# Retuning when and how fast the convolution branch is interleaved with the dense projections of each layer

A Trainium2 kernel in Tile, reviewed for correctness before it was run.

## The reference

~~~python
import jax
import jax.numpy as jnp
from jax import lax
import numpy as np
D_MODEL = 1024
BATCH = 1
SEQ = 256
DEPTH = 2
N_META = 16
EPS = 1e-6
GATE_CLAMP = 1.0 - 1e-6
CONV_DIM = D_MODEL // 2
CONV_K = 31
MLA_HEADS = D_MODEL // 128
Q_RANK = D_MODEL // 4
KV_RANK = D_MODEL // 8
NOPE_DIM = 64
ROPE_DIM = 32
V_DIM = 64
QK_DIM = NOPE_DIM + ROPE_DIM
ROPE_BASE = 10000.0
Q_BLOCK = 128
HGRN_HEADS = D_MODEL // 256
HGRN_DK = 128
HGRN_DV = (D_MODEL // 2) // HGRN_HEADS
HGRN_CHUNK = 64
D_FF = 4 * D_MODEL
N_BRANCH = 3
SPLIT_SIZES = (
    2 * CONV_DIM,
    Q_RANK,
    KV_RANK,
    ROPE_DIM,
    HGRN_HEADS * HGRN_DK,
    HGRN_HEADS * HGRN_DK,
    HGRN_HEADS * HGRN_DV,
    HGRN_HEADS * HGRN_DV,
    N_BRANCH * D_MODEL,
)
SPLIT_POINTS = tuple(int(s) for s in np.cumsum(SPLIT_SIZES)[:-1])
N_IN = int(sum(SPLIT_SIZES))
kernel_name = 'hybrid_conv_mla_hgrn2_block'
def rms_norm(x, g):
    xf = x.astype(jnp.float32)
    y = xf * lax.rsqrt(jnp.mean(xf * xf, axis=-1, keepdims=True) + EPS)
    return (y * g.astype(jnp.float32)).astype(x.dtype)
def layer_norm(x, g, b):
    xf = x.astype(jnp.float32)
    mu = jnp.mean(xf, axis=-1, keepdims=True)
    xc = xf - mu
    y = xc * lax.rsqrt(jnp.mean(xc * xc, axis=-1, keepdims=True) + EPS)
    return (y * g.astype(jnp.float32) + b.astype(jnp.float32)).astype(x.dtype)
def apply_rope(x, cos, sin):
    half = ROPE_DIM // 2
    xf = x.astype(jnp.float32)
    x1, x2 = xf[..., :half], xf[..., half:]
    out = jnp.concatenate([x1 * cos - x2 * sin, x1 * sin + x2 * cos], axis=-1)
    return out.astype(x.dtype)
def conv_module(u, conv_w, conv_b, ln_g, ln_b, w_proj):
    a, gt = jnp.split(u, 2, axis=-1)
    h = a * jax.nn.sigmoid(gt)
    h = lax.conv_general_dilated(
        h, conv_w[:, None, :].astype(h.dtype), window_strides=(1,), padding=[(CONV_K - 1, 0)],
        dimension_numbers=('NWC', 'WIO', 'NWC'), feature_group_count=CONV_DIM) + conv_b
    h = jax.nn.silu(layer_norm(h, ln_g, ln_b))
    return h @ w_proj
def causal_block_attention(q, k, v):
    B, L, H, Dq = q.shape
    n_blk = -(-L // Q_BLOCK)
    Lp = n_blk * Q_BLOCK
    qp = jnp.pad(q, ((0, 0), (0, Lp - L), (0, 0), (0, 0)))
    qb = qp.reshape(B, n_blk, Q_BLOCK, H, Dq).transpose(1, 0, 2, 3, 4)
    starts = jnp.arange(n_blk, dtype=jnp.int32) * Q_BLOCK
    k_pos = jnp.arange(L, dtype=jnp.int32)
    scale = Dq ** -0.5
    def one_block(args):
        q_blk, start = args
        s = jnp.einsum('bqhd,bkhd->bhqk', q_blk, k).astype(jnp.float32) * scale
        q_pos = start + jnp.arange(Q_BLOCK, dtype=jnp.int32)
        mask = k_pos[None, :] <= q_pos[:, None]
        s = jnp.where(mask, s, -1e30)
        p = jax.nn.softmax(s, axis=-1).astype(v.dtype)
        return jnp.einsum('bhqk,bkhd->bqhd', p, v)
    ob = lax.map(one_block, (qb, starts))
    return ob.transpose(1, 0, 2, 3, 4).reshape(B, Lp, H, V_DIM)[:, :L]
def mla(c_q, c_kv, k_rope, cos, sin, q_a_g, w_uq, kv_a_g, w_ukv, q_norm_g, k_norm_g, w_proj):
    B, L = c_q.shape[:2]
    q = (rms_norm(c_q, q_a_g) @ w_uq).reshape(B, L, MLA_HEADS, QK_DIM)
    kv = (rms_norm(c_kv, kv_a_g) @ w_ukv).reshape(B, L, MLA_HEADS, NOPE_DIM + V_DIM)
    k_nope, v = kv[..., :NOPE_DIM], kv[..., NOPE_DIM:]
    k_r = jnp.broadcast_to(k_rope[:, :, None, :], (B, L, MLA_HEADS, ROPE_DIM))
    k = jnp.concatenate([k_nope, k_r], axis=-1)
    q = rms_norm(q, q_norm_g)
    k = rms_norm(k, k_norm_g)
    q = jnp.concatenate([q[..., :NOPE_DIM], apply_rope(q[..., NOPE_DIM:], cos, sin)], axis=-1)
    k = jnp.concatenate([k[..., :NOPE_DIM], apply_rope(k[..., NOPE_DIM:], cos, sin)], axis=-1)
    o = causal_block_attention(q, k, v)
    return o.reshape(B, L, MLA_HEADS * V_DIM) @ w_proj
def hgrn2(q, f_raw, i, g, lb, norm_g, w_proj):
    B, L = q.shape[:2]
    f32 = jnp.float32
    lbf = lb.astype(f32)
    fr = f_raw.astype(f32)
    k = (1.0 - lbf) * jax.nn.sigmoid(-fr)
    log_f = jnp.log1p(-jnp.minimum(k, GATE_CLAMP))
    v = jax.nn.silu(i.astype(f32))
    qf = q.astype(f32)
    pad_front = (-N_META) % HGRN_CHUNK
    pad_back = (-(pad_front + L)) % HGRN_CHUNK
    pads = ((0, 0), (pad_front, pad_back), (0, 0))
    qf, k, v, log_f = [jnp.pad(a, pads) for a in (qf, k, v, log_f)]
    Lp = L + pad_front + pad_back
    nc = Lp // HGRN_CHUNK
    def to_chunks(a, d):
        return a.reshape(B, nc, HGRN_CHUNK, HGRN_HEADS, d).transpose(1, 0, 3, 2, 4)
    qc, kc, lfc = to_chunks(qf, HGRN_DK), to_chunks(k, HGRN_DK), to_chunks(log_f, HGRN_DK)
    vc = to_chunks(v, HGRN_DV)
    causal = jnp.tril(jnp.ones((HGRN_CHUNK, HGRN_CHUNK), dtype=bool))[:, :, None]
    def chunk_step(S, inp):
        q_c, k_c, v_c, lf_c = inp
        b = jnp.cumsum(lf_c, axis=2)
        o_inter = jnp.einsum('bhtk,bhkv->bhtv', q_c * jnp.exp(b), S)
        diff = b[:, :, :, None, :] - b[:, :, None, :, :]
        decay = jnp.where(causal, jnp.exp(jnp.where(causal, diff, 0.0)), 0.0)
        A = jnp.einsum('bhtk,bhtsk,bhsk->bhts', q_c, decay, k_c)
        o_intra = jnp.einsum('bhts,bhsv->bhtv', A, v_c)
        b_last = b[:, :, -1:, :]
        S_new = jnp.exp(b_last[:, :, 0, :])[..., None] * S + jnp.einsum(
            'bhsk,bhsv->bhkv', k_c * jnp.exp(b_last - b), v_c)
        return S_new, o_inter + o_intra
    S0 = jnp.zeros((B, HGRN_HEADS, HGRN_DK, HGRN_DV), f32)
    _, oc = lax.scan(chunk_step, S0, (qc, kc, vc, lfc))
    o = oc.transpose(1, 0, 3, 2, 4).reshape(B, Lp, HGRN_HEADS, HGRN_DV)[:, pad_front:pad_front + L]
    o = o * lax.rsqrt(jnp.mean(o * o, axis=-1, keepdims=True) + EPS)
    o = o.reshape(B, L, HGRN_HEADS * HGRN_DV) * norm_g.astype(f32)
    o = (o * jax.nn.silu(g.astype(f32))).astype(q.dtype)
    return o @ w_proj
def setup_inputs(seed: int = 0) -> dict:
    key = jax.random.key(seed)
    ks = iter(jax.random.split(key, 32))
    def nrm(shape, scale):
        return jax.random.normal(next(ks), shape, jnp.float32) * scale
    def gain(shape):
        return 1.0 + 0.1 * nrm(shape, 1.0)
    D = D_MODEL
    return {
        'x': nrm((BATCH, SEQ, D), 1.0),
        'meta': nrm((N_META, D), 1.0),
        'norm1_g': gain((DEPTH, D)),
        'w_in': nrm((DEPTH, D, N_IN), D ** -0.5),
        'conv_w': nrm((DEPTH, CONV_K, CONV_DIM), CONV_K ** -0.5),
        'conv_b': nrm((DEPTH, CONV_DIM), 0.02),
        'conv_ln_g': gain((DEPTH, CONV_DIM)),
        'conv_ln_b': nrm((DEPTH, CONV_DIM), 0.02),
        'w_conv_out': nrm((DEPTH, CONV_DIM, D), CONV_DIM ** -0.5),
        'q_a_norm_g': gain((DEPTH, Q_RANK)),
        'w_uq': nrm((DEPTH, Q_RANK, MLA_HEADS * QK_DIM), Q_RANK ** -0.5),
        'kv_a_norm_g': gain((DEPTH, KV_RANK)),
        'w_ukv': nrm((DEPTH, KV_RANK, MLA_HEADS * (NOPE_DIM + V_DIM)), KV_RANK ** -0.5),
        'q_norm_g': gain((DEPTH, QK_DIM)),
        'k_norm_g': gain((DEPTH, QK_DIM)),
        'w_attn_out': nrm((DEPTH, MLA_HEADS * V_DIM, D), (MLA_HEADS * V_DIM) ** -0.5),
        'hgrn_lb_logits': nrm((DEPTH, HGRN_HEADS * HGRN_DK), 1.0),
        'hgrn_norm_g': gain((DEPTH, HGRN_HEADS * HGRN_DV)),
        'w_hgrn_out': nrm((DEPTH, HGRN_HEADS * HGRN_DV, D), (HGRN_HEADS * HGRN_DV) ** -0.5),
        'w_out': nrm((DEPTH, D, D), D ** -0.5),
        'norm2_g': gain((DEPTH, D)),
        'w_ff1': nrm((DEPTH, D, D_FF), D ** -0.5),
        'w_ff2': nrm((DEPTH, D_FF, D), D_FF ** -0.5),
    }
def reference(x, meta, norm1_g, w_in, conv_w, conv_b, conv_ln_g, conv_ln_b, w_conv_out,
              q_a_norm_g, w_uq, kv_a_norm_g, w_ukv, q_norm_g, k_norm_g, w_attn_out,
              hgrn_lb_logits, hgrn_norm_g, w_hgrn_out, w_out, norm2_g, w_ff1, w_ff2):
    B = x.shape[0]
    D = D_MODEL
    x = jnp.concatenate([jnp.broadcast_to(meta[None].astype(x.dtype), (B, N_META, D)), x], axis=1)
    L = x.shape[1]
    half = ROPE_DIM // 2
    pos = jnp.arange(L, dtype=jnp.float32)
    inv_freq = ROPE_BASE ** (-jnp.arange(half, dtype=jnp.float32) / half)
    ang = pos[:, None] * inv_freq[None, :]
    cos = jnp.cos(ang)[None, :, None, :]
    sin = jnp.sin(ang)[None, :, None, :]
    p_lb = jax.nn.softmax(hgrn_lb_logits.astype(jnp.float32), axis=0)
    lower_bounds = jnp.cumsum(p_lb, axis=0) - p_lb[0:1]
    for l in range(DEPTH):
        h = rms_norm(x, norm1_g[l])
        u = h @ w_in[l]
        (u_conv, c_q, c_kv, k_rope, hq, hf, hi, hg, u_gate) = jnp.split(u, SPLIT_POINTS, axis=-1)
        y_a = conv_module(u_conv, conv_w[l], conv_b[l], conv_ln_g[l], conv_ln_b[l], w_conv_out[l])
        y_b = mla(c_q, c_kv, k_rope, cos, sin, q_a_norm_g[l], w_uq[l], kv_a_norm_g[l], w_ukv[l],
                  q_norm_g[l], k_norm_g[l], w_attn_out[l])
        y_c = hgrn2(hq, hf, hi, hg, lower_bounds[l], hgrn_norm_g[l], w_hgrn_out[l])
        gates = jax.nn.sigmoid(u_gate).reshape(B, L, N_BRANCH, D)
        mix = gates[:, :, 0] * y_a + gates[:, :, 1] * y_b + gates[:, :, 2] * y_c
        x = x + mix @ w_out[l]
        h2 = rms_norm(x, norm2_g[l])
        x = x + jnp.square(jax.nn.relu(h2 @ w_ff1[l])) @ w_ff2[l]
    return x[:, N_META:]
_drawn_inputs = setup_inputs
def setup_inputs(seed=0):
    import zlib
    import numpy as np
    out = dict(_drawn_inputs(seed))
    spreads = {}
    factors = {'conv_b': 3.347,
     'conv_ln_b': 6.706,
     'q_a_norm_g': 4.802,
     'kv_a_norm_g': 2.855,
     'q_norm_g': 4.829,
     'k_norm_g': 5.112}
    for name, (base, spread) in spreads.items():
        noise = np.random.default_rng([zlib.crc32(name.encode()), seed]).standard_normal(out[name].shape)
        drawn = base * np.exp(spread * noise) if base else spread * noise
        out[name] = jnp.asarray(drawn.astype(out[name].dtype))
    for name, factor in factors.items():
        out[name] = (out[name] * factor).astype(out[name].dtype)
    return out
~~~

## The kernel before

This version passed the check below.

Parts that the change does not touch are left out, as marked.

~~~python
from contextlib import ExitStack, contextmanager
import numpy as np
import concourse.bass as bass
import concourse.tile as tile
from concourse import mybir
from concourse._compat import with_exitstack
from concourse.masks import make_identity
F32 = mybir.dt.float32
F32R = mybir.dt.float32r
BF16 = mybir.dt.bfloat16
U8 = mybir.dt.uint8
AF = mybir.ActivationFunctionType
ALU = mybir.AluOpType
AX = mybir.AxisListType
P = 128
D = 1024
SEQ = 256
NM = 16
L = SEQ + NM
DEPTH = 2
EPS = 1e-6
CLAMP = 1.0 - 1e-6
KD = D // P
CT = 4
CK = 31
NH = 8
NOPE = 64
ROPE = 32
QK = NOPE + ROPE
VD = 64
HH = 4
FF = 4 * D
KF = FF // P
AHEAD = 500
NGATE = 15
NLAT = 8
BRANCHES = (1, 2, 0)
ORDER = "cffiiggccc"
WIN = (0, NM, NM + P)
WROWS = (NM, P, P)
N_HEAD_TILES = 28
C_CONV, C_CQ, C_CKV, C_KR = 0, 1024, 1280, 1408
C_HQ, C_HF, C_HI, C_HG, C_GATE = 1440, 1952, 2464, 2976, 3488
# ... lines 44 to 55 left out
PP = {}
# ... lines 57 to 61 left out
NPP = _n
NHALF = PP["n1g"][0]
CC = {}
# ... lines 65 to 69 left out
NCC = _n
@with_exitstack
def block_kernel(ctx, tc, xT_d, pp_d, cc_d, win_d, wuq_d, wukv_d, wbr_d, wout_d, wff1_d, wff2_d, out_d):
    nc = tc.nc
    pe, act, dve, pool = nc.tensor, nc.scalar, nc.vector, nc.gpsimd
    MUL, ADD, SUB = ALU.mult, ALU.add, ALU.subtract
    const = ctx.enter_context(tc.tile_pool(name="const", bufs=1))
    resid = ctx.enter_context(tc.tile_pool(name="resid", bufs=1))
    wsp = ctx.enter_context(tc.tile_pool(name="wsp", bufs=3))
    actp = ctx.enter_context(tc.tile_pool(name="actp", bufs=2))
    small = ctx.enter_context(tc.tile_pool(name="small", bufs=4))
    ps_acc = ctx.enter_context(tc.tile_pool(name="ps_acc", bufs=2, space=bass.MemoryType.PSUM))
    ps_mx = ctx.enter_context(tc.tile_pool(name="ps_mx", bufs=2, space=bass.MemoryType.PSUM))
    ps_hx = ctx.enter_context(tc.tile_pool(name="ps_hx", bufs=2, space=bass.MemoryType.PSUM))
    ps_pt = ctx.enter_context(tc.tile_pool(name="ps_pt", bufs=1, space=bass.MemoryType.PSUM))
    ps_sm = ctx.enter_context(tc.tile_pool(name="ps_sm", bufs=1, space=bass.MemoryType.PSUM))
    def fetch(src, n=1024):
        raw = wsp.tile([P, 1024], F32, name="wraw", tag="wraw")
        nc.sync.dma_start(out=raw[:, :n], in_=src[:, :n])
        return raw
    xT = resid.tile([P, KD, L], F32, name="xT")
    pp = const.tile([P, DEPTH, NPP], F32, name="pp")
# ... lines 92 to 97 left out
    pph = const.tile([P, DEPTH, NHALF], F32, name="pph")
    dve.tensor_scalar(out=pph, in0=pp[:, :, :NHALF], scalar1=0.5, scalar2=None, op0=MUL)
    ident = const.tile([P, P], F32, name="ident")
    make_identity(nc, ident)
    ident4 = const.tile([P, ROPE], F32, name="ident4")
    for b in range(4):
        pool.tensor_copy(out=ident4[ROPE * b:ROPE * (b + 1), :], in_=ident[ROPE * b:ROPE * (b + 1), ROPE * b:ROPE * (b + 1)])
    ones = const.tile([P, P], F32, name="ones")
    pool.memset(ones, 1.0)
    pickl = const.tile([P, 2], F32, name="pickl")
# ... lines 108 to 111 left out
    selc = const.tile([P, 32], F32, name="selc")
    pool.memset(selc, 0.0)
    pool.memset(selc[:, 0:1], 1.0 / 512.0)
    mhalf = const.tile([P, 24], F32, name="mhalf")
    pool.memset(mhalf, -0.5)
    omean = const.tile([P, 1], F32, name="omean")
    pool.memset(omean, 1.0 / D)
    sel96 = const.tile([P, 2, 32], F32, name="sel96")
# ... lines 120 to 122 left out
    d0 = const.tile([P, L], F32, name="d0")
# ... lines 124 to 126 left out
    hpad = const.tile([P, CT, CK - 1 + L], F32, name="hpad")
    pool.memset(hpad[:, :, 0:CK - 1], 0.0)
    cs = const.tile([P, L], F32, name="cs")
    rope = const.tile([P, 2, 3, ROPE], F32, name="rope")
    own = const.tile([P, NH], F32, name="own")
    dve.reduce_sum(out=own, in_=ident.rearrange("p (h k) -> p h k", h=NH), axis=AX.X)
    spread8 = const.tile([NM, P], F32, name="spread8")
    pool.tensor_copy(out=spread8.rearrange("p (h k) -> p h k", h=NH), in_=ident[:NM, :NM].unsqueeze(1).broadcast_to([NM, NH, NM]))
    identb = const.tile([P, P], BF16, name="identb")
    causal = const.tile([P, P], BF16, name="causal")
    causal2 = const.tile([P, 2 * (NM + P)], BF16, name="causal2")
    pool.memset(causal2, 0.0)
    zeros = const.tile([P, P], BF16, name="zeros")
    pool.memset(zeros, 0.0)
    masks = const.tile([P, 5 * P], U8, name="masks")
# ... lines 142 to 161 left out
    def psum_acc():
        return ps_acc.tile([P, 512], F32, name="acc", tag="acc")
    def psum_mx():
        return ps_mx.tile([P, 512], F32, name="mx", tag="mx")
    def psum_hx():
        return ps_hx.tile([P, 512], F32, name="hx", tag="hx")
    def psum_pt():
        return ps_pt.tile([P, 512], F32, name="pt", tag="pt")
    def psum_sm():
        return ps_sm.tile([P, 512], F32, name="sm", tag="sm")
    newest = {}
    def piece(src, raw=None):
        with tc.high_priority(offset=AHEAD):
            raw = raw or fetch(src)
            hi = wsp.tile([P, 1024], F32R, name="whi", tag="whi", bufs=4)
            act.copy(out=hi, in_=raw)
            lo = wsp.tile([P, 1024], F32R, name="wlo", tag="wlo", bufs=4)
# ... lines 179 to 188 left out
    def together():
# ... lines 190 to 194 left out
        for a, b in zip(mms, mms[1:]):
            tc.add_manual_dep(b, a.name, mybir.DependencyInfo(mybir.DependencyClass.NoSync, mybir.DependencyReason.DATA),
# ... lines 197 to 200 left out
    def spread_rows(r, dst, wins, t0):
        n = len(wins)
        dg = small.tile([P, 3, P], F32, name="dg", tag="dg", bufs=1)
# ... lines 204 to 209 left out
    WALL = ((0, 0, 128), (NM, 128, 144), (NM + P, 144, 272))
    def rms_spread(sq, wcol, wins, t0, rtile=None):
# ... lines 212 to 216 left out
        me = small.tile([P, 4], F32, name="me", tag="me")
        dve.tensor_scalar(out=me[:, :n], in0=sm[:, :n], scalar1=EPS, scalar2=None, op0=ADD)
        r = rtile if rtile is not None else small.tile([P, 4], F32, name="r", tag="r")
# ... lines 220 to 223 left out
    ssum = resid.tile([P, L], F32, name="ssum")
    wkr = resid.tile([P, KD, ROPE], F32, name="wkr")
    def add_square(dst, x, k):
        if k == 0:
            act.activation(out=dst, in_=x, func=AF.Square)
        else:
            n = x.shape[1]
            q = small.tile([P, L], F32, name="sqx", tag="sqx", bufs=1)
            act.activation(out=q[:, :n], in_=x, func=AF.Square)
            dve.tensor_tensor(out=dst, in0=dst, in1=q[:, :n], op=ADD)
    def scaled_input(l):
        return (actp.tile([P, KD, L], F32R, name="xghi", tag="ahi"), actp.tile([P, KD, L], F32R, name="xglo", tag="alo"))
# ... lines 236 to 240 left out
    lb = const.tile([P, 8, HH], F32, name="lb")
# ... lines 242 to 253 left out
    for l in range(DEPTH):
        last = l == DEPTH - 1
        T0 = NM if last else 0
        N = L - T0
# ... lines 258 to 264 left out
        hhi = actp.tile([P, KD, L], F32R, name="hhi", tag="ahi")
        hlo = actp.tile([P, KD, L], F32R, name="hlo", tag="alo")
        r1 = small.tile([P, 4], F32, name="r1", tag="r1", bufs=1)
# ... lines 268 to 272 left out
        mixer = tc.tile_pool(name=f"mixer{l}", bufs=1)
        mp = mixer.__enter__()
        t4p = tc.tile_pool(name=f"t4_{l}", bufs=7)
        t4 = t4p.__enter__()
        gpool = tc.tile_pool(name=f"gates{l}", bufs=NGATE)
        gp = gpool.__enter__()
        m2pool = tc.tile_pool(name=f"m2_{l}", bufs=1)
        m2p = m2pool.__enter__()
        rowpool = tc.tile_pool(name=f"row_{l}", bufs=1)
        rowp = rowpool.__enter__()
        def unit(name, dt=F32):
            return t4.tile([P, HH, L], dt, name=name, tag="u")
        hwpool = tc.tile_pool(name=f"hw_{l}", bufs=3)
        hwp = hwpool.__enter__()
        def pair(name):
            return hwp.tile([P, 2, L], F32, name=name, tag="hw")
        def half(name, tag, bufs):
            return m2p.tile([P, 512], F32, name=name, tag=tag, bufs=bufs)
        def row(name, tag, bufs):
            return rowp.tile([P, L], F32, name=name, tag=tag, bufs=bufs)
# ... lines 293 to 368 left out
        scr = [actp.tile([P, 2, HH, L], F32, name=f"scr{t}", tag=t) for t in ("ahi", "alo")]
# ... lines 370 to 372 left out
        def latent_steps():
# ... lines 374 to 386 left out
            ra = mp.tile([P, 4, 6], F32, name="ra")
# ... lines 388 to 395 left out
            kr = mp.tile([P, 4, 3, ROPE], F32, name="kr")
            krr = mp.tile([P, 3, 2, ROPE], F32, name="krr")
            dve.tensor_tensor(out=kr[:, 0], in0=sm[:, 32:32 + 3 * ROPE].rearrange("p (w j) -> p w j", w=3),
                              in1=r1[:, 0:3].unsqueeze(2).broadcast_to([P, 3, ROPE]), op=MUL)
            krs = mp.tile([P, 2, 3], F32, name="krs")
# ... lines 401 to 435 left out
            rq = mp.tile([P, 2, 3, NH], F32, name="rq")
# ... lines 437 to 448 left out
            kvm = m2p.tile([P, 2, NH, NM], F32R, name="kvm", tag="k", bufs=3)
# ... lines 450 to 453 left out
            rcs = small.tile([P, 1], F32, name="rcs", tag="rcs")
            dve.tensor_copy(out=rcs, in_=rcm[:, 0:1])
            mla.update(qT=qT, kT=kT, vv=vv, rq=rq)
            for w in range(3):
# ... lines 458 to 476 left out
                ks = small.tile([P, 4, NH], F32, name="ks", tag="ks")
# ... lines 478 to 496 left out
        def attention_steps():
# ... lines 498 to 506 left out
            maxs = {w: small.tile([P, 4, NH], F32, name="mxs", tag="mxs") for w in qtiles}
            metas = {w: small.tile([P, NH, NM], F32, name="pm", tag="pm", bufs=2) for w in (1, 2)}
# ... lines 509 to 634 left out
        def hgrn_steps():
# ... lines 636 to 652 left out
            at[0] = mp.tile([P, NM], F32, name="at0")
            atm = mp.tile([P, SEQ], F32, name="atm")
# ... lines 655 to 659 left out
            et = small.tile([P, 6, HH], F32, name="et", tag="et", bufs=1)
# ... lines 661 to 693 left out
                    dve.tensor_tensor(out=vb(dl), in0=vb(bb2), in1=vb(bb2)[:, :, :, hs - 1:hs].broadcast_to([P, 2, nb, 2 * hs]), op=SUB)
                    act.activation(out=vb(dl)[:, :, :, hs:], in_=vb(dl)[:, :, :, hs:], func=AF.Exp)
                    act.activation(out=vb(dl)[:, :, :, :hs], in_=vb(dl)[:, :, :, :hs], func=AF.Exp, scale=-1.0)
                    qlc = ql[:, :, :nb * hs].rearrange("p h (b n) -> p h b n", n=hs)
                    dve.tensor_tensor(out=qlc, in0=vb(qq2)[:, :, :, hs:], in1=vb(dl)[:, :, :, hs:], op=MUL)
                    dve.tensor_tensor(out=vb(kl)[:, :, :, :hs], in0=vb(kk2)[:, :, :, :hs], in1=vb(dl)[:, :, :, :hs], op=MUL)
                    ps = psum_hx()[:, :256].rearrange("p (w h t) -> p w h t", w=2, h=2)
                    for w in (1, 2):
                        q0 = (WIN[w] - o) // 2
                        for h in range(2):
                            pe.matmul(ps[:, w - 1, h, :], kl[:, h, WIN[w]:WIN[w] + P], ql[:, h, q0:q0 + 64],
                                      start=True, stop=True)
                    for w in (1, 2):
                        dve.copy_predicated(
                            out=flat2(at[w][:, hs2, :]).rearrange("p (b n) -> p b n", n=2 * hs)[:, :, hs:],
                            mask=mask_l[hs].rearrange("p (b n) -> p b n", n=hs),
                            data=flat2(ps[:, w - 1, :, :]).rearrange("p (b n) -> p b n", n=hs))
                    if hs == 8 and not last:
                        ps0 = psum_hx()
                        for h in range(2):
                            pe.matmul(ps0[own32(2 * hp + h), :8], kl[:, h, 0:NM], ql[:, h, 0:8], start=True, stop=True)
                        for h in range(2):
                            o = own32(2 * hp + h)
                            dve.copy_predicated(out=at[0][o, 8:16], mask=mask_l[8][o, o.start // 2:o.start // 2 + 8],
                                                data=ps0[o, 0:8])
                    yield
                q1, k1 = pair("q1"), pair("k1")
                act.activation(out=flat2(q1), in_=flat2(bb2), func=AF.Exp)
                ends = (15, 79, 143, 207, 271)
                for j in (1, 2, 3):
                    dve.tensor_copy(out=et[:, j, hs2], in_=q1[:, :, ends[j]])
                dve.tensor_tensor(out=et[:, 4, hs2], in0=et[:, 1, hs2], in1=et[:, 2, hs2], op=MUL)
                dve.tensor_tensor(out=et[:, 5, hs2], in0=et[:, 4, hs2], in1=et[:, 3, hs2], op=MUL)
                vb = lambda t: t[:, :, NM:].rearrange("p h (b n) -> p h b n", n=64)
                dve.tensor_tensor(out=vb(k1), in0=vb(bb2)[:, :, :, 63:64].broadcast_to([P, 2, 4, 64]), in1=vb(bb2), op=SUB)
                dve.tensor_tensor(out=k1[:, :, :NM], in0=bb2[:, :, NM - 1:NM].broadcast_to([P, 2, NM]), in1=bb2[:, :, :NM], op=SUB)
                act.activation(out=flat2(k1), in_=flat2(k1), func=AF.Exp)
                dve.tensor_tensor(out=flat2(q1), in0=flat2(q1), in1=flat2(qq2), op=MUL)
                dve.tensor_tensor(out=flat2(k1), in0=flat2(k1), in1=flat2(kk2), op=MUL)
                ps = psum_hx()[:, :256].rearrange("p (w h t) -> p w h t", w=2, h=2)
                for w in (1, 2):
                    for h in range(2):
                        pe.matmul(ps[:64, w - 1, h, :], k1[:, h, WIN[w]:WIN[w] + 64], q1[:, h, WIN[w] + 64:WIN[w] + P],
                                  start=True, stop=True)
                for w in (1, 2):
                    act.copy(out=at[w][:64, hs2, 64:], in_=ps[:64, w - 1, :, :])
                yield
                qm = pair("qm")
                bc = lambda j: et[:, j, hs2].unsqueeze(2).broadcast_to([P, 2, 64])
                pool.tensor_copy(out=qm[:, :, 16:80], in_=q1[:, :, 16:80])
                dve.tensor_tensor(out=qm[:, :, 80:144], in0=q1[:, :, 80:144], in1=bc(1), op=MUL)
                dve.tensor_tensor(out=qm[:, :, 144:208], in0=q1[:, :, 144:208], in1=bc(4), op=MUL)
                dve.tensor_tensor(out=qm[:, :, 208:272], in0=q1[:, :, 208:272], in1=bc(5), op=MUL)
                ps = psum_hx()
                with together():
                    for h in range(2):
                        pe.matmul(ps[own32(2 * hp + h), :SEQ], k1[:, h, :NM], qm[:, h, NM:], start=True, stop=True)
                for h in range(2):
                    o = own32(2 * hp + h)
                    act.copy(out=atm[o, :], in_=ps[o, :SEQ])
                dve.tensor_tensor(out=k1[:, :, 16:80], in0=k1[:, :, 16:80], in1=bc(2), op=MUL)
                dve.tensor_tensor(out=q1[:, :, 208:272], in0=q1[:, :, 208:272], in1=bc(3), op=MUL)
                ps = psum_hx()[:, :256].rearrange("p (h t) -> p h t", h=2)
                for h in range(2):
                    pe.matmul(ps[:, h, :], k1[:, h, 16:144], q1[:, h, 144:272], start=True, stop=True)
                act.copy(out=atx[:, hs2, :], in_=ps)
                yield
            yield after("i", HH - 1)
            vtok = {w: half(f"vtok{w}", "h", 6) for w in (1, 2)}
            pss = [psum_hx(), psum_hx(), psum_mx()]
            with together():
                for w in (1, 2):
                    for h in range(HH):
                        pe.transpose(pss[w - 1][:, h * P:(h + 1) * P], vt[:, h, WIN[w]:WIN[w] + P], ident)
                for h in range(HH):
                    pe.matmul(pss[2][own32(h), :P], vt[:, h, :NM], ident, start=True, stop=True)
            for w in (1, 2):
                act.activation(out=vtok[w], in_=pss[w - 1], func=AF.Copy, scale=0.5)
            for h in range(HH):
                act.activation(out=vmeta[own32(h), h * P:(h + 1) * P], in_=pss[2][own32(h), :P], func=AF.Copy, scale=0.5)
            yield
            rp = small.tile([P, 4], F32, name="rp", tag="rp", bufs=1)
            dve.scalar_tensor_tensor(out=rp[:, :3], in0=r1[:, :3], scalar=1.0 / P, in1=r1[:, :3], op0=MUL, op1=MUL)
            ychi = unit("ychi", F32R)
            yclo = unit("yclo", F32R)
            ys[2] = (ychi, yclo)
            for w in qtiles:
                r = rows(w)
                ps = psum_hx()
                with together():
                    if w == 0:
                        pe.matmul(ps[:r], at[0], vmeta, start=True, stop=True)
                    else:
                        pe.matmul(ps, atm[:, WIN[w] - NM:WIN[w] - NM + P], vmeta, start=True, stop=False)
                        for h in range(HH):
                            hc = slice(h * P, (h + 1) * P)
                            pe.matmul(ps[:, hc], at[w][:, h, :], vtok[w][:, hc], start=False, stop=(w == 1 and h == HH - 1))
                        for h in range(HH if w == 2 else 0):
                            hc = slice(h * P, (h + 1) * P)
                            pe.matmul(ps[:, hc], atx[:, h, :], vtok[1][:, hc], start=False, stop=(h == HH - 1))
                yield after("g", HH - 1)
                on = half("on", "k", 3)
                ss = small.tile([P, 3, HH], F32, name="ss", tag="ss")
                act.activation(out=on[:r], in_=ps[:r], func=AF.Square)
                dve.reduce_sum(out=ss[:r, 0, :], in_=on[:r].rearrange("p (h t) -> p h t", h=HH), axis=AX.X)
                dve.tensor_scalar(out=ss[:r, 1, :], in0=ss[:r, 0, :], scalar1=rp[:r, w:w + 1], scalar2=EPS, op0=MUL, op1=ADD)
                pool.tensor_tensor(out=ss[:r, 2, :], in0=ss[:r, 1, :], in1=mhalf[:r, :HH], op=ALU.pow)
                dve.tensor_scalar(out=ss[:r, 2, :], in0=ss[:r, 2, :], scalar1=r1[:r, w:w + 1], scalar2=None, op0=MUL)
                dve.tensor_tensor(out=on[:r].rearrange("p (h t) -> p h t", h=HH),
                                  in0=ps[:r].rearrange("p (h t) -> p h t", h=HH),
                                  in1=ss[:r, 2, :].unsqueeze(2).broadcast_to([r, HH, P]), op=MUL)
                pt = psum_hx().rearrange("p (h t) -> p h t", h=HH)
                for h in range(HH):
                    pe.transpose(pt[:, h, :r], on[:r, h * P:(h + 1) * P], ident[:r, :r])
                yt = by_head(half("yt", "k", 3))
                dve.tensor_tensor(out=yt[:, :, :r], in0=pt[:, :, :r], in1=sgt[:, :, WIN[w]:WIN[w] + r], op=MUL)
                split(ychi[:, :, WIN[w]:WIN[w] + r], yclo[:, :, WIN[w]:WIN[w] + r], yt[:, :, :r])
                yield
        def conv_steps():
            acc = mp.tile([P, CT, L], F32, name="cacc")
            for c in range(CT):
                yield after("a", c)
                a = acc[:, c, :N]
                dve.tensor_scalar(out=a, in0=hpad[:, c, T0:T0 + N], scalar1=hpar(l, "cw", c * CK), scalar2=par(l, "cb", c),
                                  op0=MUL, op1=ADD)
                yield
                for k in range(1, CK):
                    with tc.issue_after(newest["lo"]):
                        dve.scalar_tensor_tensor(out=a, in0=hpad[:, c, T0 + k:T0 + k + N], scalar=hpar(l, "cw", c * CK + k), in1=a,
                                                 op0=MUL, op1=ADD)
                    yield
            def channel_mean(src):
                part = psum_mx()
                with together():
                    for c in (3, 2, 1, 0):
                        pe.matmul(part[32 * c:32 * c + 32, :N], selc, src[:, c, :N], start=True, stop=True)
                t = row("cmean", "mr", 2)
                act.copy(out=t[:, :N], in_=part[:, :N])
                return t
            over = lambda t: t.unsqueeze(1).broadcast_to([P, CT, N])
            mean = channel_mean(acc)
            pm = psum_mx()[:, :N]
            pe.matmul(pm, ones, mean[:, :N], start=True, stop=True)
            csq = unit("csq")
            dve.tensor_tensor(out=acc[:, :, :N], in0=acc[:, :, :N], in1=over(pm), op=SUB)
            act.activation(out=csq[:, :, :N], in_=acc[:, :, :N], func=AF.Square)
            yield
            cw = ((0, 0, 128), (128, 128, 256)) if last else WALL
            rb = rms_spread(channel_mean(csq), ones[:, 0:1], cw, 0)
            dve.tensor_tensor(out=acc[:, :, :N], in0=acc[:, :, :N], in1=over(rb[:, :N]), op=MUL)
            csg2 = unit("csg2")
            yahi = unit("yahi", F32R)
            yalo = unit("yalo", F32R)
            ys[0] = (yahi, yalo)
            yield
            for c in range(CT):
                act.activation(out=csg2[:, c, :N], in_=acc[:, c, :N], func=AF.Tanh, scale=hpar(l, "clg", c), bias=hpar(l, "clb", c))
                dve.tensor_scalar(out=acc[:, c, :N], in0=acc[:, c, :N], scalar1=hpar(l, "clg", c), scalar2=hpar(l, "clb", c),
                                  op0=MUL, op1=ADD)
                dve.scalar_tensor_tensor(out=acc[:, c, :N], in0=csg2[:, c, :N], scalar=1.0, in1=acc[:, c, :N], op0=ADD, op1=MUL)
                split(yahi[:, c, T0:], yalo[:, c, T0:], acc[:, c, :N])
                yield
        gates = {}
        mix = {}
        def gate_tile(i):
            ps = win_acc(N_HEAD_TILES + i, T0)
            gates[i] = gp.tile([P, L], F32, name="gate", tag="gate")
            act.activation(out=gates[i][:, :N], in_=ps[:, :N], func=AF.Tanh, scale=0.5)
        def merge_tile(i):
            b, m = divmod(i, KD)
            yh, yl = ys[BRANCHES[b]]
            if i == 0:
                mix["sum"] = [unit(f"mix{j}") for j in range(2)]
            if i % 2 == 0:
                mix["w"] = piece(wbr_d[l, i // 2])
            bhi, blo = mix["w"]
            ps = (psum_acc, psum_hx, psum_hx)[b]()
            for k in range(4):
                o = (i % 2 * 4 + k) * P
                mm3(ps[:, :N], bhi[:, o:o + P], blo[:, o:o + P], yh[:, k, T0:], yl[:, k, T0:], k == 0, k == 3)
            g, total = gates[i], mix["sum"][m // 4][:, m % 4, :N]
            with tc.high_priority(offset=AHEAD):
                dve.scalar_tensor_tensor(out=total if b == 0 else g[:, :N], in0=g[:, :N], scalar=1.0, in1=ps[:, :N], op0=ADD, op1=MUL)
            if b > 0:
                dve.tensor_tensor(out=total, in0=total, in1=g[:, :N], op=ADD)
            if b == 2:
                if m == 0:
                    mix["hi"] = actp.tile([P, KD, L], F32R, name="mhi", tag="ahi")
                    mix["lo"] = actp.tile([P, KD, L], F32R, name="mlo", tag="alo")
                act.activation(out=mix["hi"][:, m, T0:], in_=total, func=AF.Copy, scale=0.5)
                dve.scalar_tensor_tensor(out=mix["lo"][:, m, T0:], in0=total, scalar=0.5, in1=mix["hi"][:, m, T0:].bitcast(F32),
                                         op0=MUL, op1=SUB)
        dense = [(head_tile, j) for j in range(NLAT, N_HEAD_TILES)] + [(gate_tile, i) for i in range(NGATE)]
        for i in range(3 * KD):
            dense.append((merge_tile, i))
            if i + NGATE < 3 * KD:
                dense.append((gate_tile, i + NGATE))
        head_index = {(t[0], t[1]): j - NLAT for j, t in enumerate(tiles)}
        after = lambda kind, i: head_index[kind, i]
        streams = [(latent_steps(), (2, 1)[l], 250), (hgrn_steps(), (5, 4)[l], (60, 50)[l]),
                   (attention_steps(), (12, 8)[l], (250, 300)[l]), (conv_steps(), (4, 8)[l], (330, 250)[l])]
        done, held = [0] * len(streams), [0] * len(streams)
        needs = {0: 2, KD: 1, 2 * KD: 3}
        for t, (part, i) in enumerate(dense):
            if part is merge_tile and i in needs:
                for _ in streams[needs[i]][0]:
                    pass
            part(i)
            for n, (steps, start, rate) in enumerate(streams):
                while t >= max(start, held[n]) and done[n] < (t - start + 1) * rate // 100:
                    with tc.high_priority(offset=(400, 300, 400, 0)[n]):
                        held[n] = next(steps, None) or 0
                    done[n] += 1
        mhi, mlo = mix["hi"], mix["lo"]
        hwpool.__exit__(None, None, None)
        rowpool.__exit__(None, None, None)
        m2pool.__exit__(None, None, None)
        gpool.__exit__(None, None, None)
        t4p.__exit__(None, None, None)
        mixer.__exit__(None, None, None)
        ffn = tc.tile_pool(name=f"ffn{l}", bufs=1)
        fp = ffn.__enter__()
        xhi = actp.tile([P, KD, L], F32R, name="xhi", tag="ahi")
        xlo = actp.tile([P, KD, L], F32R, name="xlo", tag="alo")
        for c in range(4):
            for s in range(2):
                m = 2 * c + s
                ohi, olo = piece(wout_d[l, m])
                ps = psum_acc() if m % 2 == 0 else psum_hx()
                for k in range(KD):
                    o = k * P
                    mm3(ps[:, :N], ohi[:, o:o + P], olo[:, o:o + P], mhi[:, k, T0:], mlo[:, k, T0:], k == 0, k == KD - 1)
                xm = xT[:, m, T0:]
                dve.tensor_tensor(out=xm, in0=xm, in1=ps[:, :N], op=ADD)
                act.activation(out=xhi[:, m, T0:], in_=xm, func=AF.Copy, scale=par(l, "n2g", m))
                dve.scalar_tensor_tensor(out=xlo[:, m, T0:], in0=xm, scalar=par(l, "n2g", m), in1=xhi[:, m, T0:].bitcast(F32),
                                         op0=MUL, op1=SUB)
                add_square(ssum[:, T0:], xm, m)
        rb2 = psum_mx()
        pe.matmul(rb2[:, :N], ones, ssum[:, T0:], start=True, stop=True)
        r2 = fp.tile([P, L], F32, name="r2")
        dve.tensor_scalar(out=r2[:, :N], in0=rb2[:, :N], scalar1=1.0 / D, scalar2=EPS, op0=MUL, op1=ADD)
        dve.reciprocal(out=r2[:, :N], in_=r2[:, :N])
        fhi = fp.tile([P, KF, L], F32R, name="fhi")
        flo = fp.tile([P, KF, L], F32R, name="flo")
        for c in range(KF // 2):
            for s in range(2):
                m = 2 * c + s
                ahi, alo = piece(wff1_d[l, m])
                ps = psum_acc() if m % 2 == 0 else psum_hx()
                for k in range(KD):
                    o = k * P
                    mm3(ps[:, :N], ahi[:, o:o + P], alo[:, o:o + P], xhi[:, k, T0:], xlo[:, k, T0:], k == 0, k == KD - 1)
                rl = fp.tile([P, L], F32, name="rl", tag="rl", bufs=3)
                act.activation(out=rl[:, :N], in_=ps[:, :N], func=AF.Relu)
                act.activation(out=fhi[:, m, :N], in_=rl[:, :N], func=AF.Square)
                dve.tensor_tensor(out=rl[:, :N], in0=rl[:, :N], in1=rl[:, :N], op=MUL)
                dve.tensor_tensor(out=flo[:, m, :N], in0=rl[:, :N], in1=fhi[:, m, :N].bitcast(F32), op=SUB)
        for m in range(KD):
            ps = psum_acc() if m % 2 == 0 else psum_hx()
            for k in range(KF):
                if k % 8 == 0:
                    bhi, blo = piece(wff2_d[l, m, k // 8])
                o = k % 8 * P
                mm3(ps[:, :N], bhi[:, o:o + P], blo[:, o:o + P], fhi[:, k, :N], flo[:, k, :N], k == 0, k == KF - 1)
            t = fp.tile([P, L], F32, name="t", tag="rl", bufs=3)
            dve.tensor_tensor(out=t[:, :N], in0=ps[:, :N], in1=r2[:, :N], op=MUL)
            dve.tensor_tensor(out=xT[:, m, T0:], in0=xT[:, m, T0:], in1=t[:, :N], op=ADD)
            if last:
                nc.scalar.dma_start(out=out_d[:, m, :], in_=xT[:, m, NM:])
            else:
                if m == 0:
                    xg = scaled_input(l + 1)
                scale_input(xg, l + 1, m)
                add_square(ssum, xT[:, m, :], m)
        ffn.__exit__(None, None, None)
def _constants():
    f32 = np.float32
    half = ROPE // 2
    pos = np.arange(L, dtype=f32)
    inv = (f32(10000.0) ** (-np.arange(half, dtype=f32) / f32(half))).astype(f32)
    ang = (pos[:, None] * inv[None, :]).astype(f32)
    cos, sin = np.cos(ang).astype(f32), np.sin(ang).astype(f32)
    c = np.zeros((P, NCC), f32)
    cs = np.ones((P, L), f32)
    cs[64:80] = cos.T
    cs[80:96] = cos.T
    cs[96:112] = -sin.T
    cs[112:128] = sin.T
    c[:, CC["cs"][0]:CC["cs"][0] + L] = cs
    for w in range(3):
        rows = slice(WIN[w], WIN[w] + P)
        o = CC["tc"][0] + w * ROPE
        c[:, o:o + half], c[:, o + half:o + ROPE] = cos[rows], cos[rows]
        o = CC["ts"][0] + w * ROPE
        c[:, o:o + half], c[:, o + half:o + ROPE] = -sin[rows], sin[rows]
    s, t = np.arange(P)[:, None], np.arange(P)[None, :]
    c[:, CC["causal"][0]:CC["causal"][0] + P] = np.where(t <= s, 0.0, -1e30)
    base = ((s // 8 == t // 8) & (s <= t)).astype(f32)
    c[:, CC["mb"][0]:CC["mb"][0] + 2 * P] = np.tile(base, (1, 2))
    for hs in (8, 16, 32):
        m = ((s // (2 * hs) == t // (2 * hs)) & (s % (2 * hs) < hs)).astype(f32)
        m = m[:, (np.arange(P) % (2 * hs)) >= hs]
        o = CC[f"m{hs}"][0]
        c[:, o:o + P] = np.tile(m, (1, 2))
    return c
def _pack(w, kt, cols):
    lead = w.shape[:-2]
    n = len(lead)
    c = w.shape[-1] // cols
    a = w.reshape(lead + (kt, P, c, cols))
    a = a.transpose(tuple(range(n)) + (n + 2, n + 1, n, n + 3))
    return np.ascontiguousarray(a.reshape(lead + (c, P, kt * cols)))
def _layout(i):
    a = {k: np.asarray(v) for k, v in i.items()}
    x = np.concatenate([a["meta"], a["x"][0]], axis=0)
    xT = x.T.reshape(KD, P, L).transpose(1, 0, 2)
    pp = np.ones((P, DEPTH, NPP), np.float32)
    def put(name, v):
        o, n = PP[name]
        pp[:, :, o:o + n] = v
    cols = lambda v: v.reshape(DEPTH, -1, P).transpose(2, 0, 1)
    put("n1g", cols(a["norm1_g"]))
    put("n2g", cols(a["norm2_g"]))
    put("cb", cols(a["conv_b"]))
    put("clg", cols(a["conv_ln_g"]))
    put("clb", cols(a["conv_ln_b"]))
    put("qag", cols(a["q_a_norm_g"]))
    put("kvag", cols(a["kv_a_norm_g"]))
    put("lbz", cols(a["hgrn_lb_logits"]))
    put("hng", cols(a["hgrn_norm_g"]))
    qg = a["q_norm_g"]
    put("qcs", np.concatenate([qg, qg[:, 80:96], qg[:, 64:80]], axis=1).T[:, :, None])
    pp[:NOPE, :, PP["kg"][0]] = a["k_norm_g"][:, :NOPE].T
    put("cw", a["conv_w"].transpose(0, 2, 1).reshape(DEPTH, CT, P, CK).transpose(2, 0, 1, 3).reshape(P, DEPTH, CT * CK))
    put("krg", np.broadcast_to(a["k_norm_g"][None, :, NOPE:], (P, DEPTH, ROPE)))
    w_in = a["w_in"]
    parts = []
    for _, _, c, n in win_tiles():
        t = _pack(w_in[:, :, c:c + n], KD, n)
        parts.append(np.pad(t, ((0, 0), (0, 0), (0, 0), (0, KD * (P - n)))))
    win = np.concatenate(parts, axis=1)
    uq = a["w_uq"].reshape(DEPTH, 256, NH, QK)
    uq = np.concatenate([uq, uq[..., 80:96], uq[..., 64:80]], axis=3).reshape(DEPTH, 256, NH * P)
    wuq = _pack(uq, 2, 512)
    ukv = a["w_ukv"].reshape(DEPTH, P, NH, NOPE + VD)
    wukv = np.ascontiguousarray(np.concatenate([ukv[..., :NOPE].reshape(DEPTH, P, 512), ukv[..., NOPE:].reshape(DEPTH, P, 512)], axis=2))
    names = ("w_conv_out", "w_attn_out", "w_hgrn_out")
    br = np.concatenate([_pack(a[names[b]], 4, P) for b in BRANCHES], axis=1)
    wbr = br.reshape(DEPTH, 3 * KD // 2, 2, P, 4 * P).transpose(0, 1, 3, 2, 4).reshape(DEPTH, 3 * KD // 2, P, 1024)
    wout = _pack(a["w_out"], KD, P)
    wff1 = _pack(a["w_ff1"], KD, P)
    wff2 = _pack(a["w_ff2"], KF, P).reshape(DEPTH, KD, P, 4, 1024).transpose(0, 1, 3, 2, 4)
    out = [xT, pp, _constants(), win, wuq, wukv, wbr, wout, wff1, wff2]
    return [np.ascontiguousarray(o) for o in out]
def kernel(**inputs):
    import concourse.bacc as _bacc
    from concourse.bass_utils import run_bass_kernel_spmd as _run
    names = ("xT", "pp", "cc", "win", "wuq", "wukv", "wbr", "wout", "wff1", "wff2")
    nc = _bacc.Bacc("TRN2", target_bir_lowering=False, num_devices=1)
    arrays, args = {}, []
    for n, v in zip(names, _layout(inputs)):
        arrays[f"in_{n}_dram"] = v
        args.append(nc.dram_tensor(f"in_{n}_dram", v.shape, mybir.dt.from_np(v.dtype), kind="ExternalInput").ap())
    args.append(nc.dram_tensor("out_0_dram", (P, KD, SEQ), F32, kind="ExternalOutput").ap())
    with tile.TileContext(nc, schedule_with_timeline_sim=True) as tc:
        block_kernel(tc, *args)
    r = _run(nc, [arrays], core_ids=[0])
    o = r.results[0]["out_0_dram"]
    return np.ascontiguousarray(o.transpose(2, 1, 0)).reshape(1, SEQ, D)
~~~

## The change

The change gives the convolution stream one start and one rate for both layers: it begins after dense item 4 and advances 3.5 steps per item. Layer 1 formerly began at item 8 with 2.5 steps per item, and layer 0 ran at 3.3. The aim is to spread the 31-tap Vector work earlier, so that the branch output is ready well before its merges and no burst of steps is drained there. The arithmetic is unchanged; only the order in which the code emits instructions moves.

~~~diff
--- before.py
+++ after.py
@@ -890,9 +890,9 @@
                 dense.append((gate_tile, i + NGATE))
         head_index = {(t[0], t[1]): j - NLAT for j, t in enumerate(tiles)}
         after = lambda kind, i: head_index[kind, i]
         streams = [(latent_steps(), (2, 1)[l], 250), (hgrn_steps(), (5, 4)[l], (60, 50)[l]),
-                   (attention_steps(), (12, 8)[l], (250, 300)[l]), (conv_steps(), (4, 8)[l], (330, 250)[l])]
+                   (attention_steps(), (12, 8)[l], (250, 300)[l]), (conv_steps(), 4, 350)]
         done, held = [0] * len(streams), [0] * len(streams)
         needs = {0: 2, KD: 1, 2 * KD: 3}
         for t, (part, i) in enumerate(dense):
             if part is merge_tile and i in needs:
~~~

## The check

The check is the build for the chip, then a run in the instruction-level simulator with its race detector on. The run must end, and the outputs must be finite and agree with the reference within bounds. The ways it can end:

A. it passes
B. a data race: two accesses to the same memory (SBUF, PSUM or DRAM) that nothing orders, a PSUM bank conflict among them
C. a semaphore race: a wait that different increments can meet, or an increment or clear that is not ordered with a wait and can change what the wait sees
D. deadlock or hang: instructions wait on each other for ever, whether the build finds the cycle, the simulator stops, or the run times out
E. NaN or inf turns up in an output or on the way
F. wrong values: finite, but they differ from the reference by more than the check allows
G. a read of memory that was never written or still holds another tile's data, or an access out of bounds
H. the build refuses the kernel: no space, an operand or instruction that the hardware rules do not allow, or a check of the builder such as low-precision accumulation
I. the chip stops the program with an error

## The review, before the run

No operand, shape, dtype or formula changes. What moves is emission order, and with it the order in which rotating tiles are first written.

**Safe: data readiness.** `yield after("a", c)` still gates each channel tile, and `part(i)` runs before the streams at the same `t`. Starting layer 1 at item 4 therefore cannot read `hpad` before the head tile of channel 0. Draining through `needs` is unchanged, so `ys[0]` exists at merge 16.

**Safe: taps.** `tc.issue_after(newest["lo"])` ties taps to weight pieces. The taps now end earlier (t≈40), so they depend on fewer merge-era pieces than in the old layer 1.

**Safe: races and semaphores.** All semaphore waits are generated by Tile, with no manual semaphores. `cacc` is a new tile in each layer. `hpad` is shared by both layers, but its dependencies are tracked.

**Safe: space and numerics.** Pool sizes do not depend on the rates, and no sum is regrouped.

**Step counts.** Each channel has 1 + 1 + 30 = 32 yields, so 128 in all. Step 129 does the mean and first writes `csq`. Step 130 does the variance. Step 131 first writes `csg2`, `yahi` and `yalo`.

`dense` holds 20 head tiles, then 15 gates, then merges alternating with gates. Merge 0 is t=35, merge 4 is t=43, merge 7 is t=49, merge 8 is t=51 and merge 16 is t=60.

- Old layer 0: (t-3)·3.3 reaches 129 at t=43, after merge 4 has been emitted in that same trip.
- Old layer 1: (t-7)·2.5 reaches 129 at t=59.
- New, both layers: (t-3)·3.5 reaches 129 at t=40 and 131 at t=41.

**Least trusted place: the seven slots of tag `"u"`.** `mix["sum"]` creates two units at merge 0, but a tile takes its slot at first write. `mix1` is first written when `m // 4 == 1`, at merge 4, t=43.

Before the change, `mix1` was written ahead of `csq` in both layers, in layer 0 by the narrowest margin. Now `csq`, `csg2`, `yahi` and `yalo` all precede `mix1`, and first writes within a tag keep code order.

Live units when layer 0 reaches `mix1`:
- Attention outputs: 2, if they are units like the other two branches. They are held until merge 7's matmuls.
- `mix0`: 1, held until merge 19.
- `ychi` and `yclo`: 2, if HGRN has reached them. It is allowed 22 steps by t=42, and the visible yields suggest about 17–21 are needed. They are held until merge 15.
- `yahi` and `yalo`: 2, held until merge 23.

That is seven, even after `csq` and `csg2` have been released. `mix1` would be the eighth, and the first release would be the attention pair after merge 7.

Merge 7 cannot get there. Merge 4's `ps` comes from `psum_acc()`, which has two buffers. It is freed only by the `scalar_tensor_tensor` that writes `total`, which is `mix1`. Gate 19 also needs one of the 15 gate slots, and gate 4's slot is freed by that same instruction.

The cycle is: `mix1` slot → attention pair released → merge 7 matmul → accumulator bank → merge 4 evacuation → `mix1` slot. Priority cannot break it, because it is a slot dependency.

The old order tolerated the same pressure. `mix1` took the seventh slot and `csq` waited, and nothing in merges 4–7 depends on `csq`.

**What could rescue it.** The attention outputs may live outside tag `"u"`. HGRN may also have more hidden yields, so that `ychi` falls after `mix1`. The omitted lines decide both. In either case the units fit and the change is only a matter of speed.

**Secondary.** `psum_mx` is shared by `channel_mean` and HGRN's `pss[2]`. In layer 1 the change moves `channel_mean` from t=59 to t=40, closer behind `pss[2]`, a possible source of another slot cycle.

Chances: A 0.39, B 0.02, C 0.01, D 0.52, E 0.01, F 0.02, G 0.01, H 0.02, I 0.00.

Forecast: D

## The result

The version deadlocked.

~~~text
DeadlockException: Deadlock detected!
Tile acc_3001 (needed by I-3002, InstMatmult from kernel.py::185) is waiting for a slot of tag 'acc' (without tag= or offset=, a tile's tag is its name) of pool 'ps_acc' (bufs=2); all of that tag's slots are held by acc_2954, acc_2974.
Tile whi_3117 (needed by I-3118, InstTensorCopy from kernel.py::177) is waiting for a slot of tag 'whi' (without tag= or offset=, a tile's tag is its name) of pool 'wsp' (bufs=4); all of that tag's slots are held by whi_2950, whi_3017, whi_3050, whi_3070.
Tile gate_2999 (needed by I-3000, InstActivation from kernel.py::861) is waiting for a slot of tag 'gate' (without tag= or offset=, a tile's tag is its name) of pool 'gates0' (bufs=15); all of that tag's slots are held by gate_2152, gate_2204, gate_2241, gate_2297, gate_2334, gate_2386, gate_2423, gate_2459, gate_2518, gate_2554, gate_2597, gate_2676, gate_2736, gate_2823, gate_2941.
Tile wraw_3217 (needed by I-3218, InstDMACopy from kernel.py::88) is waiting for a slot of tag 'wraw' (without tag= or offset=, a tile's tag is its name) of pool 'wsp' (bufs=3); all of that tag's slots are held by wraw_3115, wraw_3148, wraw_3169.
Tile mix1_2620 (needed by I-2967, InstTensorScalarPtr from kernel.py::876) is waiting for a slot of tag 'u' of pool 't4_0' (bufs=7); all of that tag's slots are held by mix0_2619, yahi_2893, yalo_2894, ybhi_1316, yblo_1317, ychi_2558, yclo_2559.
If the tiles on a line above must be live at the same time, raise bufs= for their tag or give some of them another tag.
  line 1059, in kernel: with tile.TileContext(nc, schedule_with_timeline_sim=True) as tc:
~~~

## The repair

A later version passed the same check. Against the failing version:

~~~diff
--- before.py
+++ after.py
@@ -885,19 +885,19 @@
                                          op0=MUL, op1=SUB)
         dense = [(head_tile, j) for j in range(NLAT, N_HEAD_TILES)] + [(gate_tile, i) for i in range(NGATE)]
         for i in range(3 * KD):
             dense.append((merge_tile, i))
             if i + NGATE < 3 * KD:
                 dense.append((gate_tile, i + NGATE))
         head_index = {(t[0], t[1]): j - NLAT for j, t in enumerate(tiles)}
         after = lambda kind, i: head_index[kind, i]
         streams = [(latent_steps(), (2, 1)[l], 250), (hgrn_steps(), (5, 4)[l], (60, 50)[l]),
-                   (attention_steps(), (12, 8)[l], (250, 300)[l]), (conv_steps(), 4, 350)]
+                   (attention_steps(), (12, 8)[l], (250, 300)[l]), (conv_steps(), 4, 330)]
         done, held = [0] * len(streams), [0] * len(streams)
         needs = {0: 2, KD: 1, 2 * KD: 3}
         for t, (part, i) in enumerate(dense):
             if part is merge_tile and i in needs:
                 for _ in streams[needs[i]][0]:
                     pass
             part(i)
             for n, (steps, start, rate) in enumerate(streams):
                 while t >= max(start, held[n]) and done[n] < (t - start + 1) * rate // 100:
~~~

## Why

**The lines.** The fault is the rate in `(conv_steps(), 4, 350)`. It moves the first writes of `yahi` and `yalo` ahead of the first write of `mix1`. All three share tag `"u"` of `t4.tile(...)`, whose pool has `bufs=7`.

**Code order in layer 0.** `dense` holds 20 head tiles (t=0–19) and 15 gates (t=20–34). Merges then alternate with gates, so merge 3 is t=41, gate 18 is t=42, merge 4 is t=43, gate 19 is t=44, merge 5 is t=45 and merge 7 is t=49.

The convolution uses 128 steps for its taps. Step 129 writes `csq`, step 130 calls `unit` for `csg2`, `yahi` and `yalo`, and step 131 first writes those three.

- At rate 350, `(t - start + 1) * rate // 100` gives 129 at t=40, 133 at t=41 and 136 at t=42. `yahi` and `yalo` are written before merge 4.
- At rate 330 it gives 128 at t=42 and 132 at t=43. The streams run after `part(i)`, so merge 4 is emitted first.

**The numbers in the message agree.** `acc_2954` is followed by 12 matmuls (4 values of `k`, three each), 2955–2966, and then I-2967, which writes `mix1`. `mix1` is first written when `m // 4` becomes 1, so I-2967 belongs to merge 4. `acc_2974` is followed by 24 matmuls, 2975–2998, and then `gate_2999`, so it is gate 19. `acc_3001` is therefore merge 5. `yahi_2893` lies between `gate_2823` (gate 17) and `gate_2941` (gate 18), as the step count says.

**The cycle.** The seven slots hold `mix0`, `yahi/yalo`, `ybhi/yblo` and `ychi/yclo`. The waiter, I-2967, comes at t=43. The holders that could go first are `ybhi/yblo`: they were written before merge 0, and their last readers are the matmuls of merge 7 at t=49, later than the waiter. `ychi/yclo` stay until merge 15 and `yahi/yalo` until merge 23. `mix0` stays until the third branch.

Merge 7 cannot be reached, because merge 5 has no accumulator:
- `acc_2954` waits for I-2967 to read it.
- `acc_2974` waits for I-3000, which needs a gate slot. The 15 held gates are gates 4–18. The first to go, gate 4, is read by I-2967 itself.

So `mix1` waits for merge 7, merge 7 for the banks, and the banks for the write of `mix1`. The `whi` and `wraw` lines are consequences: `whi_2950` is the weight piece that merges 4 and 5 share, and merge 5 has not run.

**The repair.** It is the single change from 350 to 330. In layer 0 it restores the exact pair of the version that passed. `mix1` then takes its slot while `yahi` and `yalo` come behind it. They can wait for `ybhi/yblo`, because nothing in merges 4–7 reads them.

In layer 1 the repair keeps the new start 4, with 330 where the first version had 250, and that passed. The earlier start in layer 1 is therefore not a fault in itself, and of the pools made per layer the exception names only `t4_0` and `gates0`.

The repair cures this schedule but leaves the structure as it was: eight units can still be wanted from seven slots. By count, step 131 stays behind merge 4 up to rate 335 and passes it at 336, since 39·336//100 = 131 (not run). A separate tag for the `mix` units, or an eighth buffer if space allows, would cut the dependence on the rate (not run).

**Not settled.** Nothing shown says whether layer 1 alone would deadlock at 350.

## On a chip

Nothing reaches a chip: the exception is raised on leaving `tile.TileContext`, while slots are being assigned, so no program is produced. The cycle is real in the chosen order and not an excess of caution in the checker. Synchronised by hand in that order, it would be the unsatisfiable set of waits that the Trainium skill's "Debugging Trainium Hangs" lists among the usual causes of a hang.

## The review in hindsight

The review was right in letter and mechanism. The deciding step was to order tiles by first write and not by the `unit` call: "`mix1` is first written when `m // 4 == 1`, at merge 4, t=43". It then set this against step 131 at t=41. Its list of seven live units, and the cycle through `psum_acc` and the gate slots, match the exception tile for tile.

Two doubts it left open are settled by the message. `ybhi/yblo` do sit in tag `'u'`. `ychi_2558` has a lower number than `mix0_2619`, so it was made before merge 0.

One sentence is at odds with the rest: "`mix1` took the seventh slot and `csq` waited". By the review's own list five units are live before `mix1` in the old order: the attention pair, `mix0` and the HGRN pair. On that list `mix1` is the sixth and `csq` can be the seventh. It is `yahi` and `yalo` that must wait for the attention pair. The conclusion is unaffected, but the slip hides where the threshold lies: by count it is step 131, not step 129. The secondary suspicion about `psum_mx` does not appear in the message.

## What to carry to other kernels

A change to an interleaving rate or start can deadlock a kernel without touching one operand, because it reorders the first writes of tiles that share a tag. For each rotating tag, list the tiles in order of first write, mark the last reader of each, and check that no waiter stands before, and blocks, the reader that would free its slot. Follow the wait through the other small pools as well: here two accumulator banks and fifteen gate slots closed the loop. Where a passing rate clears the limit by a step or two, the safety lies in that number and not in the structure.
